# A change to a kernel

A Trainium2 kernel in raw Bass. Each change is traced through the code before it is run; then its result is given, and at the end why.

## The inputs

From the reference program:

~~~python
D_MODEL = 1024
BATCH = 1
SEQ = 512
DEPTH = 4
DEC_BATCH = 8
DEC_SEQ = 1
PAST_LEN = 512
PAGE_SIZE = 128
N_MIXERS = 3
N_RET_LAYERS = (DEPTH + 2) // 3
N_POOL_LAYERS = (DEPTH + 1) // 3
N_DSA_LAYERS = DEPTH // 3
RET_HEADS = 4
RET_KEY_DIM = D_MODEL // RET_HEADS
RET_VAL_DIM = 2 * RET_KEY_DIM
RET_CHUNK = 128
RET_IN = 2 * RET_HEADS * RET_KEY_DIM + 2 * RET_HEADS * RET_VAL_DIM
POOL_WINDOWS = (2, 4, 8, 16)
POOL_GROUP_DIM = D_MODEL // len(POOL_WINDOWS)
POOL_HIST = max(POOL_WINDOWS) - 1
ATTN_HEADS = 8
ATTN_HEAD_DIM = D_MODEL // ATTN_HEADS
IDX_HEADS = 4
IDX_DIM = 64
IDX_SCALE = (IDX_HEADS ** -0.5) * (IDX_DIM ** -0.5)
TOPK_MAX = 256
DSA_Q_BLOCK = 16
DSA_IN = 3 * D_MODEL + IDX_HEADS * IDX_DIM + IDX_DIM + IDX_HEADS
FFN_DIM = -(-8 * D_MODEL // (3 * 256)) * 256
ROPE_THETA = 10000.0
LN_EPS = 1e-5
DEEPNORM_ALPHA = (2.0 * DEPTH) ** 0.25
DEEPNORM_BETA = (8.0 * DEPTH) ** -0.25
kernel_name = "hybrid_retention_pool_dsa_decoder_step"
def setup_inputs(seed: int = 0) -> dict:
    key = jax.random.key(seed)
    ks = jax.random.split(key, 24)
    n_pages = PAST_LEN // PAGE_SIZE
    n_used = DEC_BATCH * n_pages
    n_phys = n_used + (n_used + 3) // 4
    def nrm(k, shape, scale):
        return jax.random.normal(k, shape, F32) * scale
    hv = RET_HEADS * RET_VAL_DIM
    return {
        "x_prompt": nrm(ks[0], (BATCH, SEQ, D_MODEL), 1.0),
        "x_sample": nrm(ks[1], (DEC_BATCH, DEC_SEQ, D_MODEL), 1.0),
        "state_ret": nrm(ks[2], (N_RET_LAYERS, DEC_BATCH, RET_HEADS, RET_KEY_DIM, RET_VAL_DIM), 0.5),
        "state_pool": nrm(ks[3], (N_POOL_LAYERS, DEC_BATCH, POOL_HIST, D_MODEL), 1.0),
        "cache_k": nrm(ks[4], (N_DSA_LAYERS, n_phys, PAGE_SIZE, ATTN_HEADS, ATTN_HEAD_DIM), 1.0),
        "cache_v": nrm(ks[5], (N_DSA_LAYERS, n_phys, PAGE_SIZE, ATTN_HEADS, ATTN_HEAD_DIM), 1.0),
        "cache_kidx": nrm(ks[6], (N_DSA_LAYERS, n_phys, PAGE_SIZE, IDX_DIM), 1.0),
        "page_table": jax.random.permutation(ks[7], n_phys)[:n_used].reshape(DEC_BATCH, n_pages).astype(jnp.int32),
        "ret_w_in": nrm(ks[8], (N_RET_LAYERS, D_MODEL, RET_IN), D_MODEL ** -0.5),
        "ret_norm_g": 1.0 + nrm(ks[9], (N_RET_LAYERS, hv), 0.02),
        "ret_w_out": nrm(ks[10], (N_RET_LAYERS, hv, D_MODEL), hv ** -0.5 * DEEPNORM_BETA),
        "pool_w_grp": nrm(ks[11], (N_POOL_LAYERS, len(POOL_WINDOWS), POOL_GROUP_DIM, POOL_GROUP_DIM),
                          POOL_GROUP_DIM ** -0.5 * DEEPNORM_BETA),
        "pool_scale": 1.0 + nrm(ks[12], (N_POOL_LAYERS, D_MODEL), 0.02),
        "dsa_w_in": nrm(ks[13], (N_DSA_LAYERS, D_MODEL, DSA_IN), D_MODEL ** -0.5),
        "dsa_w_out": nrm(ks[14], (N_DSA_LAYERS, D_MODEL, D_MODEL), D_MODEL ** -0.5 * DEEPNORM_BETA),
        "ffn_w_in": nrm(ks[15], (DEPTH, D_MODEL, 2 * FFN_DIM), D_MODEL ** -0.5),
        "ffn_w_out": nrm(ks[16], (DEPTH, FFN_DIM, D_MODEL), FFN_DIM ** -0.5 * DEEPNORM_BETA),
        "ln_g": 1.0 + nrm(ks[17], (DEPTH, 2, D_MODEL), 0.02),
        "ln_b": nrm(ks[18], (DEPTH, 2, D_MODEL), 0.02),
    }
def setup_inputs(seed=0):
    import zlib
    import numpy as np
    out = dict(_drawn_inputs(seed))
    spreads = {}
    factors = {'ret_norm_g': 8.0, 'pool_scale': 8.0}
    for name, (base, spread) in spreads.items():
        noise = np.random.default_rng([zlib.crc32(name.encode()), seed]).standard_normal(out[name].shape)
        drawn = base * np.exp(spread * noise) if base else spread * noise
        out[name] = __import__('jax').numpy.asarray(drawn.astype(out[name].dtype))
    for name, factor in factors.items():
        out[name] = (out[name] * factor).astype(out[name].dtype)
    return out
~~~

## The kernel

This version passes the check below. Parts that the changes do not touch are left out, as marked.

~~~python
from contextlib import ExitStack
import numpy as np
import concourse.bass as bass
from concourse import mybir
P = 128
D = 1024
DC = D // P
SEQ = 512
NB = 8
T = SEQ + NB
HALF = T // 2
QT = SEQ // P
DEPTH = 4
ALPHA = (2.0 * DEPTH) ** 0.25
EPS = 1e-5
RH, RK, RV = 4, 256, 512
# ... lines 17 to 19 left out
AH, AD = 8, 128
# ... lines 21 to 29 left out
RING = 7 * Q
# ... lines 31 to 33 left out
ASCALE = float(AD) ** -0.5
# ... lines 35 to 55 left out
RET = dict(
    raw_qk=4, raw_v=4, sil_g=4, qk_hi=2, kn_hi=4, v_hi=5, att_hi=4, st_sc=8, sf_cp=2, gate_hi=5,
    rope=8, qs=4, qk_lo=2, kn_lo=4, v_lo=5, att_m=4, att_lo=4, sg_n=4, s_new=16, o_bn=5, o_ag=5, o_n=5,
    gate_m=5, gate_lo=5, z_add=8, sn_cp=1,
# ... lines 60 to 67 stand in the diff
PER = {
    "start": dict(x_tp=8, xs_tp=8, x_t=16, x_hi=8, x_lo=8, x_in=48, const=16 * 3, pages_in=16, tiny_c=2, carried=0, idr=1, **HEAD_START,
                  w_hi=0, w_lo=0, mm=0, w_in0=0, w_in1=0, w_in2=0, w_in3=0),
    "ret": RET,
    "first": dict(sil=2, h_raw=2, h_hi=2, h_lo=2, ss=4, ss_hi=4, ss_lo=4, t2_hi=1, t2_lo=1),
# ... lines 73 to 83 stand in the diff
              qi_t=2, qi_c=2, qm=13, prodi=1, ki_w=1, wcol=1, kx_t=8, kx_c=8, kx_mm=8, rel=2,
              lw=1, sc_mm=1, sc_cp=2, base=4),
    "kv": dict(d_raw=4, rot=2, d_rope=6, qa_h=2, qa_l=2, k_hi=2, k_lo=2, ks_cp=4, kk_tp=2, vv_tp=2, kn_cp=4, vn_cp=4,
               vv_hi=2, vv_lo=2, kv_out=128, s_mm=8, s_sc=8, nmx=8, p_exp=8, p_rc=8, p_n=8, p_tp=8, p_hi=8, p_lo=8,
               pv=2, o_hi=2, o_lo=2),
# ... lines 89 to 95 stand in the diff
              sc_mm="gate_m", sc_cp="kn_hi", b64_mm="sf_cp", b64="kt", qi_t="o_ag", qi_c="o_bn", qm="o_mm",
# ... lines 97 to 101 left out
def kind_of(stage):
    name = "".join(ch for ch in stage if not ch.isdigit())
    if stage == "norm0b":
        return "norm_pool"
    if name.startswith("norm"):
        return "norm"
    if name[:-1] == "fast":
        return "fast"
    if name[:-1] == "down":
        return "down_" + name[-1]
    return name
# ... lines 113 to 128 left out
        self.first, self.unit0, self.plain0, self.where = {}, {}, {}, {}
        count, unit, plain = dict.fromkeys(names, 0), 0, 0
        for stage, passes, units in STAGES:
# ... lines 132 to 138 left out
        self.total = count
    def per(self, stage):
        return {SHARED.get(n, n): per for n, per in PER[kind_of(stage)].items()}
    def here(self, stage, i=0):
        per, first = self.per(stage), self.first[stage]
        def at(name, k):
            name = SHARED.get(name, name)
            return self.sem[name], i * per.get(name, 0) + (first[name] + k)
# ... lines 147 to 156 left out
        before = 5 + 7 * (p - 1) if p else 0
# ... lines 158 to 190 left out
BIAS_AT = [0, P, 3 * P, 6 * P]
# ... lines 192 to 198 stand in the diff
        return f"down{layer}c", 0, 7
    return {0: ("ret0", RH - 1, 19), 2: ("proj2", 0, 7), 3: ("ret3", RH - 1, 19)}.get(layer)
def prompt_halves():
    return [slice(0, HALF), slice(HALF, T)]
# ... lines 203 to 207 left out
def trunk(nc, A, O):
    with ExitStack() as ctx:
        marks = Marks(nc, ctx)
        S = marks.sem
        V, C, G, M = nc.vector, nc.scalar, nc.gpsimd, nc.tensor
# ... lines 213 to 215 left out
        x_h = sb("x_h", [P, DC, T], F32R)
        x_l = sb("x_l", [P, DC, T], F32R)
        w_raw = sb("w_raw", [P, 4, SLOT])
        w_h = sb("w_h", [P, RING], F32R)
        w_l = sb("w_l", [P, RING], F32R)
        rr = sb("rr", [P, 14560], F32R)
        wf = sb("wf", [P, 11936])
        rtab = sb("rtab", [P, 2, T])
        ident = sb("ident", [P, P])
        ident_r = sb("ident_r", [P, P], F32R)
        avg = sb("avg", [P, P])
        lncol = sb("lncol", [P, 2, DEPTH * 2 * DC])
        headc = sb("headc", [P, 32])
        tiny = sb("tiny", [P, 192])
        pages = sb("pages", [1, NB * PAGES], I32)
        dsx = sb("dsx", [P, 704])
        ps = ctx.enter_context(nc.psum_tensor("ps", [P, 8, 512], F32))
# ... lines 233 to 238 left out
        tsum = wf[:, 10400:10400 + 3 * Q]
        snaps = wf[:, 0:6 * HALF].rearrange("p (q s t) -> p q s t", q=2, s=3)
        up_t = wf[:, 6 * HALF:10 * HALF].rearrange("p (q t) -> p q t", q=2)
# ... lines 242 to 247 stand in the diff
        def keys_of(i):
            if i == RH - 1:
                return view(w_h, 4 * Q, QT, RK), view(w_l, 4 * Q, QT, RK)
# ... lines 251 to 267 left out
        def qz_own(w, d):
            at = 64 + w * 64 + d * 32
            return [tiny[:, at + j * 4:at + j * 4 + 28:9] for j in range(2)]
        def hc(i, a, b):
            return headc[:, (i % 2) * 16 + a:(i % 2) * 16 + b]
# ... lines 273 to 279 stand in the diff
        d_h, d_l = view(rr, 0, DC, T), view(rr, DC * T, DC, T)
        w_now, w_was = (rr[:, 2 * DC * T + n * P:2 * DC * T + (n + 1) * P] for n in range(2))
        d_raw, d_f, d_t = view(wf, 0, 2, T), view(wf, 1040, 2, T), wf[:, 2080:2600]
# ... lines 283 to 286 left out
        dtab, itab = view(wf, 6240, 2, T), view(wf, 7280, 2, T)
        bias, sc = wf[:, 8320:9600], wf[:, 9600:10752]
        rotm, roti, causal = wf[:, 10752:10880], wf[:, 10880:11008], wf[:, 11008:11136]
        kvs = wf[:, 11136:11392].rearrange("p (w d) -> p w d", w=2)
        qs_d, ks_d, vs_d = (wf[:, 11392 + 64 * n:11456 + 64 * n].rearrange("p (h b) -> p h b", h=AH) for n in range(3))
        qi_h, qi_l = view(rr, 8320, 2, T), view(rr, 9360, 2, T)
        ki_h, ki_l = rr[:, 10400:10920], rr[:, 10920:11440]
# ... lines 294 to 299 left out
        qi_d, ki_d = view(wf, 11584, 2, NB), wf[:, 11600:11608]
# ... lines 301 to 312 left out
        idx_u, row, part = (wf[0:NB, 4660 + P * n:4660 + P * (n + 1)] for n in range(3))
# ... lines 314 to 323 left out
        def halves(ap):
            return ap.rearrange("p (h t) -> p h t", h=2)
# ... lines 326 to 340 left out
                tile = k // 2 if kind == "first" else PARTS[stage[-1]][0] + (LEAD if stage[-1] == "a" else 0) + i
# ... lines 342 to 375 left out
        def landed(stage, k, n, m):
            if (kind_of(stage), k) == ("idx", 2):
                return w_raw[:, n, 0:DC * ID].rearrange("p (c n) -> p c n", c=DC).unsqueeze(2).broadcast_to([P, DC, 2, ID])
            return w_raw[:, n, 0:m]
        def whole(stage, k, ap):
            return ap.rearrange("p (c two n) -> p c two n", c=DC, two=2) if (kind_of(stage), k) == ("idx", 2) else ap
        def half_of(w, n):
# ... lines 383 to 405 stand in the diff
        def multiply(pe, stage, i, k, rhs_h, rhs_l, cs, part=None):
            n = slot_of(stage, i, k)
# ... lines 408 to 415 stand in the diff
                        mm = M.matmul(ps[:, 2 * (n % 2) + b, 0:HALF], lhs[:, c, :], rhs[:, c, cols],
                                      start=(c == 0 and term == 0), stop=(c == cs - 1 and term == 2))
            if part[-1] == cs - 1:
                mm.then_inc(S["mm"], 1)
        def multiply_half(pe, stage, i, k, rhs_h, rhs_l, cs, b):
            n = slot_of(stage, i, k)
            pe.wait_ge(*unit_mark("w_lo", stage, i, k))
            wh = half_of(w_h, n).rearrange("p (c n) -> p c n", n=P)
            wl = half_of(w_l, n).rearrange("p (c n) -> p c n", n=P)
            cols = prompt_halves()[b]
# ... lines 426 to 430 left out
        def multiply_first(pe, stage, rhs_h, rhs_l):
            at = marks.here(stage)
            pe.wait_ge(*unit_mark("w_lo", stage, 0, 1))
            def chunk(k, c, terms=(0, 1, 2)):
                n = slot_of(stage, 0, k) % 2
                wh = half_of(w_h, n)[:, c * P:(c + 1) * P]
                wl = half_of(w_l, n)[:, c * P:(c + 1) * P]
# ... lines 438 to 519 left out
        def _(pool):
# ... lines 521 to 672 left out
            for stage, n, units in STAGES:
# ... lines 674 to 691 left out
                elif kind_of(stage) == "ret":
                    last = "start" if stage == "ret0" else f"norm{int(stage[3:]) - 1}b"
# ... lines 694 to 696 left out
        def _(act):
            def x_hi(at, c, ready):
                act.wait_ge(*at(ready, (c + 1) * (2 if ready == "x_t" else 1)))
                C.activation(x_h[:, c, :], x[:, c, :], ACT.Copy).then_inc(S["x_hi"], 1)
            def start(stage):
                at = marks.here(stage)
                act.wait_ge(*at("x_in", 48))
                C.activation(ident_r[:], ident[:], ACT.Copy).then_inc(S["idr"], 1)
                for c in range(DC):
                    x_hi(at, c, "x_t")
                for k in range(2):
                    split_hi(act, *marks.next_unit(next(s for s, _, u in STAGES if u), 0, 0, k))
            def ret(stage):
# ... lines 710 to 716 stand in the diff
                        act.wait_ge(*unit_mark("mm", stage, i, k))
# ... lines 718 to 720 left out
                    def raw_qk(n):
                        if i:
                            act.wait_ge(*marks.here(stage, i - 1)("ot", n + 1))
                        C.activation(halves(raw[:, n]), acc[slot_of(stage, i, n) % 2], ACT.Copy,
                                     scale=1.0 if n < 2 else RK ** -0.5).then_inc(S["raw_qk"], 1)
                    def raw_v(n):
                        act.wait_ge(*at("rope", 8 if n >= 2 else 4))
                        C.activation(halves(raw[:, n]), acc[slot_of(stage, i, 4 + n) % 2], ACT.Copy).then_inc(S["raw_v"], 1)
                    def silu_g(n):
                        C.activation(halves(sg[:, n]), acc[slot_of(stage, i, 8 + n) % 2], ACT.Silu).then_inc(S["sil_g"], 1)
# ... lines 731 to 735 left out
                    def kn_hi(t):
                        act.wait_ge(*at("kt", t // 2 + 1))
                        C.activation(kn_h[:, t], ps[:, 4 + t // 2, (t % 2) * RK:(t % 2 + 1) * RK], ACT.Copy,
                                     scale=hc(i, t, t + 1)).then_inc(S["kn_hi"], 1)
# ... lines 740 to 754 left out
                    def gate_hi(i, t):
                        gate_h, _ = gated(i)
                        act.wait_ge(*marks.here(stage, i)("gate_m", t + 1))
                        cols = slice(t * P, (t + 1) * P) if t < QT else slice(SEQ, T)
# ... lines 759 to 784 left out
                    tail(2)
# ... lines 786 to 791 stand in the diff
                    if 0 < i < RH - 1:
                        for k in range(12, 20):
                            joined(i - 1, k)
# ... lines 795 to 855 left out
                def joined(i, k):
                    act.wait_ge(*unit_mark("mm", stage, i, k))
                    split_next(split_hi, act, stage, i, k)
                for i in range(RH):
                    before_gates(i)
# ... lines 861 to 868 stand in the diff
                act.wait_ge(*at_z("z_add", m + 1))
                if m >= 2:
                    act.wait_ge(*at("sum_q", m - 1))
                C.activation(sq[:, m % 2], x[:, m, :], ACT.Square).then_inc(S["sq"], 1)
            def pooling(stage):
                at = marks.here(stage)
                C.activation(w_now, ident[:], ACT.Copy, scale=1.0 / WIDE - 1.0).then_inc(S["w_id"], 1)
                C.activation(w_was, ident[:], ACT.Copy, scale=1.0 / WIDE).then_inc(S["w_id"], 1)
# ... lines 877 to 885 left out
                def d_hi(g):
# ... lines 887 to 890 left out
                for g in range(4):
# ... lines 892 to 895 left out
                    for m in range(2):
                        if g:
                            act.wait_ge(*at("z_add", 2 * g - 1 + m))
# ... lines 899 to 903 left out
            def d_copy(at, k, stage, i, unit, slot):
                act.wait_ge(*unit_mark("mm", stage, i, unit))
# ... lines 906 to 919 stand in the diff
                C.activation(kix_n, view(ps[:, 7], P, QT, ID), ACT.Copy).then_inc(S["ki_cp"], 1)
# ... lines 921 to 1056 left out
            def fast(stage, n):
# ... lines 1058 to 1069 left out
                for p in range(n):
# ... lines 1071 to 1084 left out
                    C.activation(sil[:, p % 2, 0:HALF], c11_t[:, p % 2], ACT.Silu).then_inc(S["sil0"], 1)
# ... lines 1086 to 1097 left out
            def down(stage, last):
                at = marks.here(stage)
# ... lines 1100 to 1107 stand in the diff
                        act.wait_ge(*unit_mark("mm", stage, 0, k))
# ... lines 1109 to 1123 stand in the diff
                    act.wait_ge(*at("ln_e", c + 1))
                    col = which * DC + c
                    C.activation(x[:, c, :], ln_e[:, c], ACT.Identity, scale=lncol[:, 0, col:col + 1],
                                 bias=lncol[:, 1, col:col + 1]).then_inc(S["x_n"], 1)
# ... lines 1128 to 1130 left out
                C.activation(yout_s[0:NB, 0:512], ps[0:NB, 4, :], ACT.Copy).then_inc(S["y_cp"], 1)
# ... lines 1132 to 1139 stand in the diff
                    def affine(to):
                        return C.activation(to[:, c, :], ln_e[:, c], ACT.Identity, scale=lncol[:, 0, col:col + 1],
                                            bias=lncol[:, 1, col:col + 1])
                    if stage == "norm0b" and c < DC - 2:
                        affine(x).then_inc(S["x_n"], 1)
                    elif c == 0:
                        affine(x_h).then_inc(S["x_hi"], 1)
                        affine(x).then_inc(S["x_n"], 1)
                    else:
                        affine(x).then_inc(S["x_n"], 1)
# ... lines 1150 to 1178 left out
        def _(dve):
            def x_lo(at, c, normed=False, skipped=0):
# ... lines 1181 to 1198 left out
            def add_up(at, m):
                if m == 0:
                    V.tensor_copy(sum_s, x[:, 0, :]).then_inc(S["sum_s"], 1)
# ... lines 1202 to 1207 stand in the diff
                dve.wait_ge(*at("sum_q", m))
                V.tensor_tensor(sum_q, sum_q, sq[:, m % 2], ALU.add).then_inc(S["sum_q"], 1)
            def ret(stage):
# ... lines 1211 to 1216 stand in the diff
                        dve.wait_ge(*at("raw_qk", 2 * n + 2))
# ... lines 1218 to 1226 left out
                        V.tensor_tensor(f[:, 0], f[:, 0], two[:, 1], ALU.subtract).then_inc(S["rope"], 1)
                        V.tensor_tensor(f[:, 1], f[:, 1], two[:, 0], ALU.add).then_inc(S["rope"], 1)
# ... lines 1229 to 1239 left out
                    def v_lo(n):
                        dve.wait_ge(*at("v_hi", n + 1))
                        if n < VC:
                            cols = slice(n * P, (n + 1) * P)
# ... lines 1244 to 1450 left out
                def joined(i, k):
# ... lines 1452 to 1458 stand in the diff
                for k in range(12, 20):
                    joined(RH - 1, k)
                    dve.wait_ge(*marks.here(stage, RH - 1)("z_add", k - 11))
                    add_up(marks.here(sums(stage)), k - 12)
            def pooling(stage):
# ... lines 1464 to 1482 left out
                for g, w in enumerate(WINDOWS):
                    xs = x[:, 2 * g:2 * g + 2, 0:SEQ]
# ... lines 1485 to 1496 left out
                    else:
                        last = xs
                        for l in range(g + 1):
# ... lines 1500 to 1503 left out
                            last = to
# ... lines 1505 to 1521 left out
                    dve.wait_ge(*at("d_hi", g + 1))
                    V.tensor_tensor(d_l[:, 2 * g:2 * g + 2], dd, d_h[:, 2 * g:2 * g + 2].bitcast(F32), ALU.subtract
                                    ).then_inc(S["d_lo"], 1)
# ... lines 1525 to 1528 left out
            def d_rotate(at, k, tab, slot, to, bank=4):
                dve.wait_ge(*at("rot", k + 1))
                dve.wait_ge(*at("d_rope", 3 * k))
                V.tensor_tensor(halves(d_t), ps[:, bank:bank + 2, 0:HALF], halves(tab[:, 1]), ALU.mult).then_inc(S["d_rope"], 1)
                V.tensor_tensor(d_f[:, to], d_raw[:, slot], tab[:, 0], ALU.mult).then_inc(S["d_rope"], 1)
                dve.wait_ge(*at("d_rope", 3 * k + 2))
                V.tensor_tensor(d_f[:, to], d_f[:, to], d_t, ALU.add).then_inc(S["d_rope"], 1)
# ... lines 1536 to 1551 stand in the diff
                    w, to, ev = (t + 1) * P, SC_AT[t], (t - 1) * 5 + h
# ... lines 1553 to 1556 left out
                    else:
                        dve.wait_ge(*at("sc", ev))
                        V.scalar_tensor_tensor(sc[:, to:to + w], rl[:, n % 2, 0:w], wi[:, t, h:h + 1], sc[:, to:to + w],
                                               ALU.mult, ALU.add).then_inc(S["sc"], 1)
# ... lines 1561 to 1891 left out
            def down(stage, kind):
                at = marks.here(stage)
                then = {"down_a": "b", "down_b": "c"}.get(kind)
                then = then and "fast" + stage[4:-1] + then
                for k in range(8):
                    dve.wait_ge(*unit_mark("mm", stage, 0, k))
                    if kind in ("down_b", "down_c"):
                        V.tensor_tensor(halves(x[:, k]), acc[k % 2], halves(x[:, k]), ALU.add).then_inc(S["z_add"], 1)
                    else:
# ... lines 1901 to 1907 stand in the diff
                    elif k < 6:
                        split_next(split_lo, dve, stage, 0, k)
# ... lines 1910 to 1913 left out
                    else:
# ... lines 1915 to 1957 stand in the diff
                    copy_rows(7)
                    dve.wait_ge(*end("ys_tp", 2))
                    V.tensor_copy(yout_s[0:NB, 512:D], ps[0:NB, 5, :]).then_inc(S["y_cv"], 1)
# ... lines 1961 to 1970 stand in the diff
                    x_lo(at, c, True, skipped)
# ... lines 1972 to 1996 left out
        def _(pe):
# ... lines 1998 to 2227 left out
            def pooling(stage):
# ... lines 2229 to 2242 left out
                def wide_window(m, shifts):
# ... lines 2244 to 2246 left out
                    for j in shifts:
                        first = j + j % 2
# ... lines 2249 to 2260 left out
                for g in range(4):
# ... lines 2262 to 2265 left out
                    wh, wl = (half_of(w, slot)[:, 0:512].rearrange("p (c n) -> p c n", c=2) for w in (w_h, w_l))
# ... lines 2267 to 2273 left out
            def rotate(at, k, m, slot, bank=4):
                for b, cols in enumerate(prompt_halves()):
                    mm = M.matmul(ps[:, bank + b, 0:HALF], m, d_raw[:, slot, cols], start=True, stop=True)
                mm.then_inc(S["rot"], 1)
            def index(stage):
                at = marks.here(stage)
# ... lines 2280 to 2294 stand in the diff
                    turn(ps[:, 6, t * P:(t + 1) * P], d_raw[:, 1, t * P:(t + 1) * P], P)
                    turn(ps[:, 7, P + t * ID:P + (t + 1) * ID], d_f[0:ID, 0, t * P:(t + 1) * P], ID)
                turn(ps[0:NB, 7, 0:P], d_raw[:, 1, SEQ:T], P)
                turn(ps[0:NB, 7, 384:448], d_f[0:ID, 0, SEQ:T], ID).then_inc(S["wi_tp"], 1)
                pe.wait_ge(*at("d_lo", 3))
                for n in range(12):
# ... lines 2301 to 2304 left out
                    three(ps[:, 4 + n % 4, 0:w], qi_h[rows, h // 2, tile], qi_l[rows, h // 2, tile], ki_h[rows, 0:w],
                          ki_l[rows, 0:w]).then_inc(S["s_idx"], 1)
# ... lines 2307 to 2535 left out
            def down(stage):
# ... lines 2537 to 2542 left out
                for k in range(1, 8):
                    pe.wait_ge(*(at("h_raw", 0) if k < 2 else at("z_add", k - 1)))
                    multiply(pe, stage, 0, k, h_h, h_l, cs)
            def hold(n):
                for _ in range(n):
                    M.matmul(ps[:, 0, 0:2 * P], ident_r[:], ident_r[:].unsqueeze(1).broadcast_to([P, 2, P]),
                             start=True, stop=True)
            def norm(stage, before):
                at = marks.here(stage)
                held = stage not in ("norm0b", "norm3b")
# ... lines 2553 to 2580 stand in the diff
            for stage, n, units in STAGES:
                kind = kind_of(stage)
# ... lines 2583 to 2669 left out
~~~

## The check

Each version is built for the chip and then run in the instruction-level simulator with its race detector on. The run must end, and the outputs must be finite and agree with the reference within bounds. A version can fail by a data race, a semaphore race, a deadlock, NaN or inf, wrong values, a read of memory that it has not written, or a refusal by the build. The simulator fills memory that was never written with NaN and refuses most reads of bytes that still belong to an earlier tile.

## Change 1, to the kernel above

~~~diff
--- before.py
+++ after.py
@@ -60,8 +60,7 @@
     rs_e=5, rs_p=5, kt=2, vt=5, att=4, o_mm=4, vb=8, so_mm=4, sf_mm=2, ot=5,
     head_in=48, sf_out=16, st_in0=32, st_in1=32, st_in2=32, st_in3=32,
     st_out0=32, st_out1=32, st_out2=32, st_out3=32, xs=0)
-NORM = dict(stat=3, ln_v=4, ln_sd=1, ln_rs=1, ln_b=1, ln_d=8, ln_e=8, x_n=8, x_hi=8, x_lo=8)
-STAT_AT = 300
+NORM = dict(stat=2, ln_m=1, ln_v=2, ln_sd=1, ln_rs=1, ln_d=8, ln_e=8, x_n=8, x_hi=8, x_lo=8)
 WIDE = WINDOWS[-1]
 NORM_POOL = dict(NORM, x_hi=2, x_lo=2)
 HEAD_START = dict(z_add=8, h_lo=2, sil=1, h_raw=1, d_rope=3, o_lo=1, p_lo=1, pv=1, vv_tp=1)
@@ -73,11 +72,11 @@
     "fast": dict(prod=7, snap1=1, snap2=1, snap3=1, c11=1, c12=1, c22=1, t13=1, t2=1, t4=1, g1_hi=1, g1_lo=1, g2_hi=1, g2_lo=1,
                  g3_hi=1, g3_lo=1, sil0=1, sil=1, h_raw=1, h_hi=1, h_lo=1),
     "down_a": dict(z_add=8, t2_hi=1, t2_lo=1), "down_b": dict(z_add=8, t2_hi=1, t2_lo=1),
-    "down_c": dict(z_add=8, sq=8, sum_s=8, sum_q=8),
-    "sums": dict(sq=8, sum_s=8, sum_q=8),
+    "down_c": dict(z_add=8, sq=8, sum_s=7, sum_q=7),
+    "sums": dict(sq=8, sum_s=7, sum_q=7),
     "norm": NORM, "norm_pool": NORM_POOL,
     "pool": dict(pl_in=16 * 3, pl_tail=2, pl_hist=2, pl_out=16 * 3, tail_cp=2, w_id=2, w_mm=1, w_cp=1, win=41, d_hi=4, d_lo=4, y_sc=8,
-                 z_add=8, sq=8, sum_s=8, sum_q=8),
+                 z_add=8, sq=8, sum_s=7, sum_q=7),
     "idx": dict(tab_in=16 * 5, kv_out=32, d_raw=4, rot=3, d_rope=9, d_hi=3, d_lo=3, wi_tp=1,
                 ki_cp=4, s_idx=12, rl=12, sc=15, sv_i=3, kx_in=16 * 32, pt_in=16 * 3, pk_in=16),
     "q": dict(pick=96, bias=4, d_raw=8, rot=8, d_rope=8, q_hi=8, q_lo=8, qs_cp=8,
@@ -89,7 +88,7 @@
     "past": dict(sp_pick=48, row=10, row_t=1, row_c=1, b64_mm=1, b64=2, qc=8, kmm=8, kr_v=8, pz=1, s64=1, pr=1,
                  sm=2, smx=2, sm_e=1, sm_n=2, pt_t=1, dg=1, pc=1, ov=1, om=1, oh=1, osum=2, o_hi=1, o_lo=1,
                  **{f"kp_in{b}": 32 for b in range(8)}),
-    "proj": dict(z_add=8, sq=8, sum_s=8, sum_q=8, rtab_in=16),
+    "proj": dict(z_add=8, sq=8, sum_s=7, sum_q=7, rtab_in=16),
     "end": dict(y_tp=8, ys_tp=2, y_cp=5, y_cv=5, y_out=64),
 }
 SHARED = dict(w_id="p_exp", w_mm="s_mm", w_cp="vv_hi", ki_w="qs", wcol="att", kx_t="att_m", kx_c="att_hi", kx_mm="att_lo", rel="gate_hi", lw="gate_lo",
@@ -192,7 +191,7 @@
 def sums(stage):
     return "sums" + stage[3:]
 LAG = 3
-EARLY = 4
+EARLY = 2
 def last_unit(stage):
     layer = int(stage[4:-1])
     if stage[-1] == "b":
@@ -242,6 +241,7 @@
         c11_t = wf[:, 10 * HALF:12 * HALF].rearrange("p (q t) -> p q t", q=2)
         sil, h_raw = view(wf, 4160, 2, T), view(wf, 5200, 2, T)
         sum_s, sum_q = (wf[:, n * T:(n + 1) * T] for n in range(2))
+        mean_q = wf[:, 2 * T:3 * T]
         sq, ln_e = view(wf, 2080, 2, T), view(wf, 2080, DC, T)
         qk_h, qk_l = view(rr, 0, 4, T), view(rr, 2080, 4, T)
         v_h, v_l = view(rr, 6240, QT + 1, RV), view(rr, 8800, QT + 1, RV)
@@ -273,7 +273,6 @@
         bn = tiny[:, 0:30].rearrange("p (t s) -> p t s", t=5)
         mv = tiny[:, 30:40].rearrange("p (t s) -> p t s", t=5)
         ve, rs, mhalf = tiny[:, 40:45], tiny[:, 45:50], tiny[:, 50:51]
-        lve, lrs = tiny[:, 51:56], tiny[:, 56:61]
         hist, inv, tail = wf[:, 6240:7264], wf[:, 7264:7328], wf[:, 7328:8352]
         win = [view(wf, 8352, 2, SEQ), view(wf, 9376, 2, SEQ)]
         dd, ysc = view(wf, 10400, 2, T), view(wf, 4160, 2, T)
@@ -383,23 +382,25 @@
             return w[:, (n % 2) * SLOT:(n % 2 + 1) * SLOT]
         def arrived(stage, i, k):
             return S[f"w_in{slot_of(stage, i, k)}"], (marks.unit(stage, i, k) // 4 + 1) * 16
-        def home(w, stage, k, n):
-            if (kind_of(stage), k) == ("first", 2):
+        def third(stage, i, k):
+            return kind_of(stage) in ("first", "idx", "ret") and (i, k) == (0, 2)
+        def home(w, stage, i, k, n):
+            if third(stage, i, k):
                 return w[:, 5 * Q:7 * Q]
             return half_of(w, n)
         def split_hi(act, stage, i, k):
             n, m = slot_of(stage, i, k), columns(stage, i, k)
             act.wait_ge(*arrived(stage, i, k))
-            C.activation(whole(stage, k, home(w_h, stage, k, n)[:, 0:m]), landed(stage, k, n, m), ACT.Copy).then_inc(S["w_hi"], 1)
+            C.activation(whole(stage, k, home(w_h, stage, i, k, n)[:, 0:m]), landed(stage, k, n, m), ACT.Copy).then_inc(S["w_hi"], 1)
         def split_lo(dve, stage, i, k):
             n, m = slot_of(stage, i, k), columns(stage, i, k)
             dve.wait_ge(*unit_mark("w_hi", stage, i, k))
-            V.tensor_tensor(whole(stage, k, home(w_l, stage, k, n)[:, 0:m]), landed(stage, k, n, m),
-                            whole(stage, k, home(w_h, stage, k, n)[:, 0:m].bitcast(F32)),
+            V.tensor_tensor(whole(stage, k, home(w_l, stage, i, k, n)[:, 0:m]), landed(stage, k, n, m),
+                            whole(stage, k, home(w_h, stage, i, k, n)[:, 0:m].bitcast(F32)),
                             ALU.subtract).then_inc(S["w_lo"], 1)
         def split_next(which, eng, stage, i, k):
             then = marks.next_unit(stage, i, k, 2)
-            if then and kind_of(then[0]) != "fast":
+            if then and kind_of(then[0]) != "fast" and not third(*then):
                 if which is split_hi:
                     eng.wait_ge(*unit_mark("mm", stage, i, k))
                 which(eng, *then)
@@ -408,8 +409,8 @@
             part = part or range(cs)
             if part[0] == 0:
                 pe.wait_ge(*unit_mark("w_lo", stage, i, k))
-            wh = home(w_h, stage, k, n).rearrange("p (c n) -> p c n", n=P)
-            wl = home(w_l, stage, k, n).rearrange("p (c n) -> p c n", n=P)
+            wh = home(w_h, stage, i, k, n).rearrange("p (c n) -> p c n", n=P)
+            wl = home(w_l, stage, i, k, n).rearrange("p (c n) -> p c n", n=P)
             for c in part:
                 for lhs, rhs, term in ((wh, rhs_h, 0), (wh, rhs_l, 1), (wl, rhs_h, 2)):
                     for b, cols in enumerate(prompt_halves()):
@@ -710,7 +711,7 @@
                 at0 = marks.here(stage)
                 act.wait_ge(*at0("x_lo", 0))
                 act.wait_ge(*at0("x_hi", 0))
-                C.activation(x[:], x[:], ACT.Copy, scale=ALPHA).then_inc(S["xs"], 1)
+                split_hi(act, stage, 0, 2)
                 def before_gates(i):
                     at = marks.here(stage, i)
                     def step(k, evacuate=None):
@@ -786,6 +787,8 @@
                     step(3, lambda: raw_qk(3))
                     qk_hi(1)
                     step(4, lambda: raw_v(0))
+                    if i == 0:
+                        C.activation(x[:], x[:], ACT.Copy, scale=ALPHA).then_inc(S["xs"], 1)
                     act.wait_ge(*at("head_in", 48))
                     step(5, lambda: raw_v(1))
                     tail(5)
@@ -861,8 +864,9 @@
                 for k in range(12, 20):
                     if k == 19:
                         square(marks.here(sums(stage)), marks.here(stage, RH - 1), 6)
+                    joined(RH - 1, k)
+                    if k == 19:
                         square(marks.here(sums(stage)), marks.here(stage, RH - 1), 7)
-                    joined(RH - 1, k)
                     if 12 < k < 19:
                         square(marks.here(sums(stage)), marks.here(stage, RH - 1), k - 13)
             def square(at, at_z, m):
@@ -906,14 +910,16 @@
                 C.activation(halves(d_raw[:, slot]), acc[unit % 2], ACT.Copy).then_inc(S["d_raw"], 1)
             def index(stage):
                 at = marks.here(stage)
-                for k in range(4):
-                    if k >= 2:
-                        act.wait_ge(*at("d_rope", 3 * (k - 2) + 3))
-                    d_copy(at, k, stage, 0, k, k % 2)
-                    split_next(split_hi, act, stage, 0, k)
-                    if k < 3:
-                        act.wait_ge(*at("d_rope", 3 * k + 3))
-                        C.activation(qi_h[:, k, :] if k < 2 else ki_h, d_f[:, k % 2], ACT.Copy).then_inc(S["d_hi"], 1)
+                split_hi(act, stage, 0, 2)
+                d_copy(at, 0, stage, 0, 0, 0)
+                d_copy(at, 1, stage, 0, 1, 1)
+                split_next(split_hi, act, stage, 0, 1)
+                for k in range(3):
+                    act.wait_ge(*at("d_rope", 3 * k + 3))
+                    C.activation(qi_h[:, k, :] if k < 2 else ki_h, d_f[:, k % 2], ACT.Copy).then_inc(S["d_hi"], 1)
+                    if k < 2:
+                        d_copy(at, k + 2, stage, 0, k + 2, k)
+                        split_next(split_hi, act, stage, 0, k + 2)
                 act.wait_ge(*at("wi_tp", 1))
                 C.activation(wi, view(ps[:, 6], 0, QT, P)[:, :, P - IH:P], ACT.Copy, scale=ISCALE).then_inc(S["ki_cp"], 1)
                 C.activation(wi_s[0:NB, :], ps[0:NB, 7, P - IH:P], ACT.Copy, scale=ISCALE).then_inc(S["ki_cp"], 1)
@@ -1100,8 +1106,6 @@
                 then = {"down_a": "b", "down_b": "c"}.get(kind_of(stage))
                 then = then and "fast" + stage[4:-1] + then
                 for k in range(8):
-                    if last and k == 7:
-                        square(at, at, k)
                     if k < 6 or not then:
                         split_next(split_hi, act, stage, 0, k)
                     else:
@@ -1109,15 +1113,17 @@
                         group_hi(then, 0, 1 if k == 6 else 3)
                     if then and k == 5:
                         lone_hi(stage, then)
-                    if last and k < 7:
+                    if last:
                         square(at, at, k)
             def copy_rows(at, c):
                 act.wait_ge(*at("y_tp", c + 1))
                 C.activation(yout[:, :, c * P:(c + 1) * P], view(ps[:, c % 4], 0, QT, P), ACT.Copy).then_inc(S["y_cp"], 1)
             def last_norm(stage, which):
                 at, end = marks.here(stage), marks.here("end")
-                act.wait_ge(*at("ln_v", 4))
-                C.activation(lve, lve, ACT.Sqrt).then_inc(S["ln_sd"], 1)
+                act.wait_ge(*at("stat", 1))
+                C.activation(halves(mean_q), ps[:, 4:6, 0:HALF], ACT.Square).then_inc(S["ln_m"], 1)
+                act.wait_ge(*at("ln_v", 2))
+                C.activation(sum_q, sum_q, ACT.Sqrt).then_inc(S["ln_sd"], 1)
                 for name in ("st_out0", "st_out1", "st_out2", "st_out3", "sf_out", "pl_out"):
                     act.wait_ge(*end(name, 0))
                 for c in range(DC):
@@ -1132,8 +1138,10 @@
                 copy_rows(end, 6)
             def norm(stage, which):
                 at = marks.here(stage)
-                act.wait_ge(*at("ln_v", 4))
-                C.activation(lve, lve, ACT.Sqrt).then_inc(S["ln_sd"], 1)
+                act.wait_ge(*at("stat", 1))
+                C.activation(halves(mean_q), ps[:, 4:6, 0:HALF], ACT.Square).then_inc(S["ln_m"], 1)
+                act.wait_ge(*at("ln_v", 2))
+                C.activation(sum_q, sum_q, ACT.Sqrt).then_inc(S["ln_sd"], 1)
                 for c in range(DC):
                     act.wait_ge(*at("ln_e", c + 1))
                     col = which * DC + c
@@ -1202,6 +1210,8 @@
                     dve.wait_ge(*at("sq", 1))
                     V.tensor_copy(sum_q, sq[:, 0]).then_inc(S["sum_q"], 1)
                     return
+                if m == DC - 1:
+                    return
                 dve.wait_ge(*at("sum_s", m))
                 V.tensor_tensor(sum_s, sum_s, x[:, m, :], ALU.add).then_inc(S["sum_s"], 1)
                 dve.wait_ge(*at("sq", m + 1))
@@ -1211,6 +1221,7 @@
                 dve.wait_ge(*marks.here(stage)("const", 0))
                 if stage != "ret0":
                     dve.wait_ge(*marks.here(stage)("rtab_in", 0))
+                split_lo(dve, stage, 0, 2)
                 def before_gates(i):
                     at = marks.here(stage, i)
                     def rope(n):
@@ -1452,7 +1463,7 @@
                     dve.wait_ge(*unit_mark("mm", stage, i, k))
                     V.tensor_tensor(halves(x[:, k - 12]), acc[slot_of(stage, i, k) % 2], halves(x[:, k - 12]), ALU.add
                                     ).then_inc(S["z_add"], 1)
-                    if (i, k) != (RH - 1, 19):
+                    if (i, k) < (RH - 1, 18):
                         split_next(split_lo, dve, stage, i, k)
                 for i in range(RH):
                     before_gates(i)
@@ -1536,16 +1547,19 @@
             def index(stage):
                 at = marks.here(stage)
                 dve.wait_ge(*at("tab_in", 80))
-                for k in range(4):
-                    split_next(split_lo, dve, stage, 0, k)
-                    if k < 3:
-                        d_rotate(at, k, itab, k % 2, k % 2)
-                        dve.wait_ge(*at("d_rope", 3 * k + 3))
-                        keep = qi_d[:, k] if k < 2 else ki_d
-                        V.tensor_copy(keep, d_f[:, k % 2, SEQ:T]).then_inc(S["sv_i"], 1)
-                        dve.wait_ge(*at("d_hi", k + 1))
-                        hi, lo = (qi_h[:, k, :], qi_l[:, k, :]) if k < 2 else (ki_h, ki_l)
-                        V.tensor_tensor(lo, d_f[:, k % 2], hi.bitcast(F32), ALU.subtract).then_inc(S["d_lo"], 1)
+                split_lo(dve, stage, 0, 2)
+                for k in range(3):
+                    d_rotate(at, k, itab, k % 2, k % 2, 4 + 2 * (k % 2))
+                    if k == 0:
+                        split_next(split_lo, dve, stage, 0, 1)
+                    dve.wait_ge(*at("d_rope", 3 * k + 3))
+                    keep = qi_d[:, k] if k < 2 else ki_d
+                    V.tensor_copy(keep, d_f[:, k % 2, SEQ:T]).then_inc(S["sv_i"], 1)
+                    dve.wait_ge(*at("d_hi", k + 1))
+                    hi, lo = (qi_h[:, k, :], qi_l[:, k, :]) if k < 2 else (ki_h, ki_l)
+                    V.tensor_tensor(lo, d_f[:, k % 2], hi.bitcast(F32), ALU.subtract).then_inc(S["d_lo"], 1)
+                    if k < 2:
+                        split_next(split_lo, dve, stage, 0, k + 2)
                 dve.wait_ge(*at("ki_cp", 4))
                 for n in range(12):
                     t, h = n // 4 + 1, n % 4
@@ -1901,7 +1915,7 @@
                         V.scalar_tensor_tensor(halves(x[:, k]), halves(x[:, k]), ALPHA, acc[k % 2], ALU.mult, ALU.add
                                                ).then_inc(S["z_add"], 1)
                     if not then:
-                        if k < 7:
+                        if k < 6:
                             split_next(split_lo, dve, stage, 0, k)
                         dve.wait_ge(*at("z_add", k + 1))
                         add_up(at, k)
@@ -1915,43 +1929,37 @@
                         group_lo(then, 0, 1 if k == 6 else 3)
             def norm(stage):
                 at = marks.here(stage)
-                mean, square = (ps[:, 6 + n, STAT_AT:STAT_AT + QT + 1] for n in range(2))
                 def less_mean(c):
                     V.tensor_tensor(halves(ln_e[:, c]), halves(x[:, c]), ps[:, 4:6, 0:HALF], ALU.subtract
                                     ).then_inc(S["ln_d"], 1)
-                dve.wait_ge(*at("stat", 1))
-                dve.wait_ge(*at("sum_q", 0))
+                last = last_unit(stage)
+                if last:
+                    split_next(split_lo, dve, *last[0:2], last[2] - 1)
+                dve.wait_ge(*at("stat", 2))
+                dve.wait_ge(*at("ln_m", 1))
+                V.scalar_tensor_tensor(halves(sum_q), ps[:, 6:8, 0:HALF], EPS, halves(mean_q), ALU.add, ALU.subtract
+                                       ).then_inc(S["ln_v"], 1)
+                dve.wait_ge(*at("ln_v", 1))
+                V.tensor_scalar(sum_q, sum_q, EPS, None, ALU.max).then_inc(S["ln_v"], 1)
                 for c in range(EARLY):
                     less_mean(c)
-                dve.wait_ge(*at("stat", 2))
-                V.tensor_copy(lve, mean).then_inc(S["ln_v"], 1)
-                dve.wait_ge(*at("ln_v", 1))
-                V.tensor_tensor(lve, lve, lve, ALU.mult).then_inc(S["ln_v"], 1)
-                dve.wait_ge(*at("stat", 3))
-                dve.wait_ge(*at("ln_v", 2))
-                V.tensor_tensor(lve, square, lve, ALU.subtract).then_inc(S["ln_v"], 1)
-                dve.wait_ge(*at("ln_v", 3))
-                V.tensor_scalar(lve, lve, 0.0, EPS, ALU.max, ALU.add).then_inc(S["ln_v"], 1)
                 dve.wait_ge(*at("ln_sd", 1))
-                V.reciprocal(lrs, lve).then_inc(S["ln_rs"], 1)
-                if last_unit(stage):
-                    split_next(split_lo, dve, *last_unit(stage))
+                V.reciprocal(sum_q, sum_q).then_inc(S["ln_rs"], 1)
                 def copy_rows(c):
                     dve.wait_ge(*end("y_tp", c + 1))
                     V.tensor_copy(yout[:, :, c * P:(c + 1) * P], view(ps[:, c % 4], 0, QT, P)).then_inc(S["y_cv"], 1)
                 skipped = DC - 2 if stage == "norm0b" else 0
-                less_mean(EARLY)
-                dve.wait_ge(*at("ln_b", 1))
+                dve.wait_ge(*at("ln_rs", 1))
                 if stage == f"norm{DEPTH - 1}b":
                     end = marks.here("end")
                     for name in ("st_out0", "st_out1", "st_out2", "st_out3", "sf_out", "pl_out"):
                         dve.wait_ge(*end(name, 0))
                     for c in range(DC):
                         dve.wait_ge(*at("ln_d", c + 1))
-                        V.tensor_tensor(halves(ln_e[:, c]), halves(ln_e[:, c]), ps[:, 6:8, 0:HALF], ALU.mult
+                        V.tensor_tensor(halves(ln_e[:, c]), halves(ln_e[:, c]), halves(sum_q), ALU.mult
                                         ).then_inc(S["ln_e"], 1)
-                        if c + EARLY + 1 < DC:
-                            less_mean(c + EARLY + 1)
+                        if c + EARLY < DC:
+                            less_mean(c + EARLY)
                         if c in (4, 6):
                             copy_rows(c - 3)
                     copy_rows(5)
@@ -1961,10 +1969,12 @@
                     return
                 for c in range(DC):
                     dve.wait_ge(*at("ln_d", c + 1))
-                    V.tensor_tensor(halves(ln_e[:, c]), halves(ln_e[:, c]), ps[:, 6:8, 0:HALF], ALU.mult
+                    V.tensor_tensor(halves(ln_e[:, c]), halves(ln_e[:, c]), halves(sum_q), ALU.mult
                                     ).then_inc(S["ln_e"], 1)
-                    if c + EARLY + 1 < DC:
-                        less_mean(c + EARLY + 1)
+                    if c + EARLY < DC:
+                        less_mean(c + EARLY)
+                    if c == 0 and last:
+                        split_next(split_lo, dve, *last)
                     if c and not skipped:
                         x_lo(at, c - 1, True)
                 for c in (range(skipped, DC) if skipped else (DC - 1,)):
@@ -2280,15 +2290,15 @@
                 pe.wait_ge(*at("z_add", 0))
                 multiply_first(pe, stage, x_h, x_l)
                 pe.wait_ge(*at("tab_in", 80))
-                for k in range(4):
-                    if k >= 2:
-                        pe.wait_ge(*at("d_raw", k - 1))
-                        multiply(pe, stage, 0, k, x_h, x_l, DC)
-                    if k < 3:
-                        pe.wait_ge(*at("d_raw", k + 1))
-                        if k:
-                            pe.wait_ge(*at("d_rope", 3 * k))
-                        rotate(at, k, roti, k % 2)
+                for k in range(2):
+                    pe.wait_ge(*at("d_raw", k + 1))
+                    rotate(at, k, roti, k % 2, 4 + 2 * k)
+                multiply(pe, stage, 0, 2, x_h, x_l, DC)
+                multiply(pe, stage, 0, 3, x_h, x_l, DC, range(2))
+                pe.wait_ge(*at("d_raw", 3))
+                pe.wait_ge(*at("d_rope", 3))
+                rotate(at, 2, roti, 0)
+                multiply(pe, stage, 0, 3, x_h, x_l, DC, range(2, DC))
                 pe.wait_ge(*at("d_rope", 9))
                 pe.wait_ge(*at("d_raw", 4))
                 for t in range(QT):
@@ -2553,28 +2563,15 @@
                 pe.wait_ge(*at("z_add", -1))
                 if held:
                     hold(11)
-                pe.wait_ge(*at("sum_s", 0))
-                for b, cols in enumerate(prompt_halves()):
-                    mm = M.matmul(ps[:, 4 + b, 0:HALF], avg[:], sum_s[:, cols], start=True, stop=True)
-                mm.then_inc(S["stat"], 1)
-                for n, (total, name) in enumerate(((sum_s, "sum_s"), (sum_q, "sum_q"))):
-                    pe.wait_ge(*at(name, 0))
-                    for t in range(QT + 1):
-                        first = t * P if t < QT else T - P
-                        mm = M.matmul(ps[:, 6 + n, STAT_AT + t:STAT_AT + t + 1], total[:, first:first + P], avg[:, 0:1],
-                                      start=True, stop=True)
+                for bank, total, added, part, ready in ((4, sum_s, "sum_s", x[:, DC - 1], "z_add"),
+                                                        (6, sum_q, "sum_q", sq[:, (DC - 1) % 2], "sq")):
+                    pe.wait_ge(*at(added, 0))
+                    for b, cols in enumerate(prompt_halves()):
+                        M.matmul(ps[:, bank + b, 0:HALF], avg[:], total[:, cols], start=True, stop=False)
+                    pe.wait_ge(*at(ready, 0))
+                    for b, cols in enumerate(prompt_halves()):
+                        mm = M.matmul(ps[:, bank + b, 0:HALF], avg[:], part[:, cols], start=False, stop=True)
                     mm.then_inc(S["stat"], 1)
-                if held:
-                    hold(10)
-                pe.wait_ge(*at("ln_rs", 1))
-                for b, cols in enumerate(prompt_halves()):
-                    for t in range(QT + 1):
-                        a, e = max(t * P, cols.start), min(t * P + P, cols.stop)
-                        if a < e:
-                            first = t * P if t < QT else T - P
-                            mm = M.matmul(ps[:, 6 + b, a - cols.start:e - cols.start], lrs[:, t:t + 1].to_broadcast([P, P]),
-                                          ident[:, a - first:e - first], start=True, stop=True)
-                mm.then_inc(S["ln_b"], 1)
                 if held:
                     hold(13)
             pe.wait_ge(S["tiny_c"], 2)
~~~

### Trace

1. Hunks in order.
- `NORM`: `stat` 3→2, `ln_m` added, `ln_v` 4→2, `ln_b` and `STAT_AT` gone.
- `sum_s`/`sum_q` 8→7 in `down_c`, `sums`, `pool`, `proj`.
- `EARLY` 4→2.
- `mean_q` = wf 1040:1560; `lve`, `lrs` removed.
- `third`, `home`: unit (0,2) of `first`, `idx` and `ret` sits in w_h/w_l 5Q:7Q; `split_next` skips it; `multiply` follows.
- ACT `ret`: `split_hi` of unit 2 first, `xs` scaling moved behind step 4; `square` reordered at k 19.
- ACT `index`, `down`, both norms rewritten.
- DVE: `add_up` returns at m 7; `ret`, `joined`, `index`, `down`, `norm` change.
- PE: `index` uses banks 4,5 and 6,7 for rotation; `norm` accumulates in 4,5 and 6,7.

2. Counts. `add_up` raises `sum_s` at m=0, then at m=1..6: 7, as is `sum_q`. All four stage kinds that list 8 become 7. `sq` stays 8. `square(7)` waits `sum_q` 6, raised by m=5, the last reader of `sq[:,1]`. In `norm`, `stat` is raised twice, `ln_m` once, `ln_v` twice. These agree with `PER`.

3. PE statistics. The full sum is `total` (chunks 0..6) plus chunk 7: `x[:, DC - 1]` under `z_add` 0 and `sq[:, 1]` under `sq` 0, each mark taken at the norm stage and so meaning all 8. Each bank gets `start=True` then `start=False, stop=True` over the same 260 columns. The Trainium skill's PSUM page says a first_mm clears only its own bank's bits; bank 5's start leaves bank 4 accumulating. 260 fp32 fits a bank.

4. Do the statistic reads lose their source early? `sq[:,1]` is wf 2600:3120, which is `ln_e[:,1]`. `less_mean(1)` now stands after `dve.wait_ge(*at("stat", 2))`, raised by the last matmul reading `sq`. `sum_q` is overwritten by DVE after that same wait. `x` is rewritten only through `ln_e`, later still. These are ordered.

5. Bank conflicts inside norm. ACT reads 4,5 after `stat` 1 while PE fills 6,7: different banks. DVE waits `ln_m` 1 before `less_mean` reads 4,5, so ACT and DVE do not overlap. `hold(13)` writes bank 0 only. The `scalar_tensor_tensor` takes one tensor from PSUM and `mean_q` from SBUF, which is legal. `stat`, `ln_m`, `ln_v`, `ln_sd`, `ln_rs` chain the same-engine and cross-engine dependences of `sum_q` and `mean_q` inside `norm`.

6. Arithmetic: (E[x²] + EPS) − mean², then max with EPS, root, reciprocal. The old form was max(var, 0) + EPS. The two are equal apart from rounding.

7. Who else owns wf 1040:1560? Of the printed views, `snaps` (0:1560) in fast stages and `d_f` in idx and kv. All fast products feed the down matmuls that precede `z_add` 8. The ret views are left out; the new write follows `stat` 1, after the sums.

8. Unit order. In `down_c` and `proj`, DVE splits for k=0..5; k=6 and 7 move to `norm` through `last[2] - 1` and `last`. In ret, `(i, k) < (RH - 1, 18)` excludes 18 and 19, and `last_unit` returns k 19, so 18 and 19 are done in `norm`. Each unit is split once, in order. The first lo split sits before the `stat` wait; ACT has issued its hi split before finishing its squares. The second comes at c=0, ahead of `multiply_first`, which waits for it. For the last norm, `if then` guards the missing successor.

9. `square` in ret at k=19: `square(6)` needs `z_add` 7 and `sum_q` 5; `joined(19)` needs only `mm` and the load; `square(7)` needs `z_add` 8. DVE makes 8 without needing ACT's k-19 split. No cycle.

10. Third slot. RING is 7Q; the unit is DC·P = 1024 columns. `tsum` bounds 3Q by 1536, and `keys_of` places head 3's keys from 4Q, QT·RK = 1024 columns. That overlaps 5Q:6Q. Does it clash? The third unit is only i=0, read long before head 3's keys. Its hi split comes after `x_lo` 0, after the previous stage's matmuls. ret's order on ACT is unit 2, then step 1's unit 3, so the `w_hi` count stays right; DVE likewise.

11. Does ret's PE still wait for bank 0,1's evacuation before unit 2, now that `w_lo` of unit 2 no longer implies `raw_qk(0)`? The PE lines are left out. Elsewhere such waits are explicit (`z_add` k−1 in `down`, `d_raw` in `index`), but that does not settle this one. For `first`, whether unit 2 is split directly is also left out.

12. `xs` now follows `raw_v(0)`, which needs `rope` 4. Its readers begin with the `z_add` of units 12 on; step 4 comes earlier. `x_lo` was already awaited, so scaling x cannot spoil the split. No printed line waits for `xs`.

13. `index` trip by trip. PE: rotate 0 (banks 4,5) after `d_raw` 1; rotate 1 (banks 6,7) after `d_raw` 2. Unit 2 goes to banks 0,1 (evacuated by `d_raw` 1), unit 3's first two chunks to 2,3 (`d_raw` 2). ACT needs `d_rope` 3, gives `d_hi` 1, copies unit 2: `d_raw` 3. Rotate 2 waits `d_raw` 3 and `d_rope` 3, so bank 4's reader is done. Unit 3 then ends with `range(2, DC)`; its accumulation is untouched by banks 4,5. DVE passes 4, 6, 4 as bank, matching PE.

14. Deadlock there? DVE's `split_next(0,2)` needs ACT's q-unit 0 hi, after `d_copy` 2, after `mm` of unit 2, after `w_lo` of unit 2, already given. `split_next(0,3)` needs unit 3's `mm`, which needs rotate 2, which needs only `d_rope` 3. It advances. The transposes to 6,7 wait `d_rope` 9, after bank 6,7's DVE read. `d_raw[:,1]` is rewritten only after `d_rope` 6.

15. `EARLY` 2 lets DVE read banks 4,5 until c=5, where it ended at c=2. Can PE reuse them sooner? `multiply` uses banks 0..3; `rotate` follows all x chunks. The `ys_tp` transposes into banks 4 and 5 at the end are left out. If they rested only on `x_n` 4, the old order would cover them and the new one would not; no printed line shows that.

16. Weighing: nothing printed fails. The riskiest new access is DVE overwriting the `sq` and `sum_q` bytes PE reads, closed by `dve.wait_ge(*at("stat", 2))`. Remaining doubt lies in ret's PE waits and the final `ys_tp` writes, where a race would be the form. The forecast is a pass.

Verdict before the run: it passes the check (chance of passing: 68 in 100).

### Result

The version passed the check. It also gave the right result on a Trainium2 chip.

## Why change 1 passed

A near version failed with a data race:

~~~text
PsumBankConflict: PSUM bank conflict (core 0): DVE READ(ps) and the earlier Activation READ(ps) both use PSUM bank 4, partitions 0-31, and nothing orders them: the earlier instruction is Activation instruction #269 and engine DVE is only synchronized with Activation instructions through #267.
Prior Instruction I-2938 : ACT Activation wait:S[stat]>=1 out=[dt.float32@wf_set+1040:[[11936, 128], [1, 520]]] in=[dt.float32@ps_set+2048:[[4096, 128], [512, 2], [1, 260]], 0, 1, 0] func=ActivationFunctionType.Square  update:S[ln_m]++1
[cut]
~~~

From that version to this one (the hunks that bear on the fault; 8 others are left out):

~~~diff
--- before.py
+++ after.py
@@ -1124,4 +1123,6 @@
                 act.wait_ge(*at("stat", 1))
                 C.activation(halves(mean_q), ps[:, 4:6, 0:HALF], ACT.Square).then_inc(S["ln_m"], 1)
+                act.wait_ge(*at("ln_v", 2))
+                C.activation(sum_q, sum_q, ACT.Sqrt).then_inc(S["ln_sd"], 1)
                 for name in ("st_out0", "st_out1", "st_out2", "st_out3", "sf_out", "pl_out"):
                     act.wait_ge(*end(name, 0))
@@ -1140,4 +1141,6 @@
                 act.wait_ge(*at("stat", 1))
                 C.activation(halves(mean_q), ps[:, 4:6, 0:HALF], ACT.Square).then_inc(S["ln_m"], 1)
+                act.wait_ge(*at("ln_v", 2))
+                C.activation(sum_q, sum_q, ACT.Sqrt).then_inc(S["ln_sd"], 1)
                 for c in range(DC):
                     act.wait_ge(*at("ln_e", c + 1))
@@ -1931,8 +1936,4 @@
                 if last:
                     split_next(split_lo, dve, *last[0:2], last[2] - 1)
-                dve.wait_ge(*at("stat", 1))
-                dve.wait_ge(*at("sum_q", 0))
-                for c in range(EARLY):
-                    less_mean(c)
                 dve.wait_ge(*at("stat", 2))
                 dve.wait_ge(*at("ln_m", 1))
@@ -1940,5 +1941,9 @@
                                        ).then_inc(S["ln_v"], 1)
                 dve.wait_ge(*at("ln_v", 1))
-                V.tensor_scalar(sum_q, sum_q, EPS, None, ALU.max).then_inc(S["ln_rs"], 1)
+                V.tensor_scalar(sum_q, sum_q, EPS, None, ALU.max).then_inc(S["ln_v"], 1)
+                for c in range(EARLY):
+                    less_mean(c)
+                dve.wait_ge(*at("ln_sd", 1))
+                V.reciprocal(sum_q, sum_q).then_inc(S["ln_rs"], 1)
                 def copy_rows(c):
                     dve.wait_ge(*end("y_tp", c + 1))
~~~

The easiest place to break was banks 4 and 5, which both ACT and DVE now read in `norm`. ACT runs `C.activation(halves(mean_q), ps[:, 4:6, 0:HALF], ACT.Square)` after `stat` 1; DVE's `less_mean` subtracts `ps[:, 4:6, 0:HALF]`. In this version DVE first executes `dve.wait_ge(*at("ln_m", 1))`, the mark that Square raises, and calls `less_mean` only after it.

The near version called `less_mean` straight after `dve.wait_ge(*at("stat", 1))` and `dve.wait_ge(*at("sum_q", 0))`. Neither orders it behind the Square. The message names that Square (I-2938, bank 4, Activation #269) and says DVE was synchronized only through #267; the DVE read's own line is cut, but the only DVE read of bank 4 that the diff shows ahead of the wait on `ln_m` is `less_mean`.

The rule comes from the message and from the Trainium skill's PSUM page: two engines on one bank and quadrant collide even when both only read. In the kernel before the change, the printed ACT `norm` code took a root of `lve` in SBUF and read no PSUM, so early `less_mean` had no rival there.

The other new risk, `ln_e[:, 1]` landing on `sq[:, 1]` that PE now reads, is closed by `dve.wait_ge(*at("stat", 2))`.

The trace in hindsight. The forecast was right. Step 5 decided it: "DVE waits `ln_m` 1 before `less_mean` reads 4,5", exactly the order the near version lacked. Step 4 closed the reuse of `sq` and `sum_q`.

Step 14 is false where it says rotate 2 "needs only `d_rope` 3": PE also executes `pe.wait_ge(*at("d_raw", 3))`. ACT's copy of unit 2 raises that mark after `d_rope` 3 and unit 2's matmul, which PE issues earlier, so there is still no cycle. Step 8 is loose where it says that k=7 moves to `norm`: the old `norm` already split it through `last_unit(stage)`, and only k=6 (18 in `ret`) is new there.

Steps 11, 12 and 15 left doubts on unprinted lines: PE's waits in `ret`, what orders the `xs` scaling, and the `ys_tp` transposes. The pass settles these for the simulated run; steps 10 and 11 also leaned on unseen order in `ret`.

To carry over. When a change gives a second engine a read of a PSUM bank, check that each other engine's access to that bank and quadrant is ordered before or after the new instruction, for example by a mark that one raises and the other waits on, directly or through other instructions; a shared wait on the producer does not order two readers.
